# A change to a kernel

A Trainium2 kernel in Tile. Each change is traced through the code before it is run; then its result is given, and at the end why.

## The inputs

From the reference program:

~~~python
D_MODEL = 1024
BATCH = 1
SEQ = 128
DEPTH = 2
DEC_BATCH = 1
DEC_SEQ = 256
PAST_LEN = 128
GRID_W = 64
MLA_HEADS = 6
MLA_NOPE = 64
MLA_ROPE = 32
MLA_QK = MLA_NOPE + MLA_ROPE
MLA_V = 64
Q_LORA = 256
KV_LORA = 128
NA_HEADS = 6
NA_HD = 64
NA_KR = 8
NA_KW = 16
DF_HEADS = 4
DF_HD = 64
DF_QK = 32
MLA_W = MLA_HEADS * MLA_V
NA_W = NA_HEADS * NA_HD
DF_W = DF_HEADS * DF_HD
MIX_W = MLA_W + NA_W + DF_W
SPLIT_SIZES = (Q_LORA, KV_LORA, MLA_ROPE, NA_W, NA_W, NA_W, DF_W, DF_W, DF_W)
IN_COLS = Q_LORA + KV_LORA + MLA_ROPE + 3 * NA_W + 3 * DF_W
D_FF = -(-8 * D_MODEL // (3 * 256)) * 256
ROPE_BASE = 10000.0
EPS = 1e-6
Q_BLOCK = 128
NEG = -1e30
kernel_name = 'hybrid_mla_natten_diff_dit_step'
~~~

The reference program's inputs, by name, type and shape:

~~~text
x_prompt: float32 [1, 128, 1024]
x_sample: float32 [1, 256, 1024]
cache_mla_ckv: float32 [1, 2, 128, 128]
cache_mla_krope: float32 [1, 2, 128, 32]
cache_na_k: float32 [1, 2, 6, 128, 64]
cache_na_v: float32 [1, 2, 6, 128, 64]
cache_df_k: float32 [1, 2, 4, 128, 64]
cache_df_v: float32 [1, 2, 4, 128, 64]
c: float32 [1, 1024]
c_ctx: float32 [1024]
w_mod: float32 [2, 1024, 6144]
b_mod: float32 [2, 6144]
g_mix: float32 [2, 1024]
w_in: float32 [2, 1024, 2336]
g_qa: float32 [2, 256]
w_uq: float32 [2, 256, 576]
g_kva: float32 [2, 128]
w_ukv: float32 [2, 128, 768]
g_mla_q: float32 [2, 96]
g_mla_k: float32 [2, 96]
g_na_q: float32 [2, 64]
g_na_k: float32 [2, 64]
na_rpb: float32 [2, 6, 15, 31]
g_df_q: float32 [2, 32]
g_df_k: float32 [2, 32]
df_lq1: float32 [2, 32]
df_lk1: float32 [2, 32]
df_lq2: float32 [2, 32]
df_lk2: float32 [2, 32]
g_df_sub: float32 [2, 64]
w_out: float32 [2, 1024, 1024]
g_ffn: float32 [2, 1024]
w_gate: float32 [2, 1024, 2816]
w_up: float32 [2, 1024, 2816]
w_down: float32 [2, 2816, 1024]
~~~

## The kernel

This version passes the check below. Parts that the changes do not touch are left out, as marked.

~~~python
import math
from contextlib import ExitStack
import numpy as np
import concourse.bass as bass
import concourse.tile as tile
from concourse import mybir
from concourse._compat import with_exitstack
F32 = mybir.dt.float32
F32R = mybir.dt.float32r
AF = mybir.ActivationFunctionType
ALU = mybir.AluOpType
AX = mybir.AxisListType
P = 128
DM = 1024
KD = DM // P
NT = 384
NL = 256
# ... lines 18 to 23 left out
GRID_W = 64
CHUNKS = ((0, 416), (416, 384), (800, 384), (1184, 384), (1568, 512), (2080, 256))
PC_BMOD, PC_GMIX, PC_GFFN, PC_GQA, PC_GKVA, PC_NAQ, PC_NAK, PC_SUB, PC_MQ, PC_MK, PC_W = (
    0, 48, 56, 64, 66, 67, 68, 69, 70, 71, 72)
PR_MQ, PR_MK, PR_NAK, PR_DQ, PR_DK, PR_KVA, PR_L, PR_W = 0, 96, 192, 256, 288, 320, 448, 576
CA_CKV, CA_KR, CA_NAK, CA_NAV, CA_DFK, CA_DFV, CA_W = 0, 128, 160, 544, 928, 1184, 1440
KEY0 = {"P": 0, 0: 128, 1: 256, 2: 384}
@with_exitstack
def trunk(ctx: ExitStack, tc, xT_d, cv_d, pcol_d, prow_d, cache_d, dfk_d, rope_d, bias_d, ident_d,
          w_mod, w_in, w_uq, w_ukv, w_out, w_gate, w_up, w_down, yT_d, new_d):
    nc = tc.nc
    PSUM = bass.MemoryType.PSUM
    cst = ctx.enter_context(tc.tile_pool(name="cst", bufs=1))
    act = ctx.enter_context(tc.tile_pool(name="act", bufs=1))
    par = ctx.enter_context(tc.tile_pool(name="par", bufs=1))
    raw = ctx.enter_context(tc.tile_pool(name="raw", bufs=3))
    wsp = ctx.enter_context(tc.tile_pool(name="wsp", bufs=3))
    sm = ctx.enter_context(tc.tile_pool(name="sm", bufs=4))
    ps_m = ctx.enter_context(tc.tile_pool(name="ps_m", bufs=1, space=PSUM))
    cnt = [0]
    def nm(s):
        cnt[0] += 1
        return f"{s}_{cnt[0]}"
    def bank(pool, tag):
        return pool.tile([P, 512], F32, tag=tag, name=nm(tag))
    pools = {}
    def phase(name, **tags):
        if "es" in pools:
            pools["es"].close()
            pools.clear()
        pools["es"] = e = ExitStack()
        for t, n in tags.items():
            pools[t] = e.enter_context(tc.tile_pool(name=f"ps_{name}_{t}", bufs=n, space=PSUM))
    def acc(tag="a"):
        return bank(pools[tag], tag)
    def small(n):
        return sm.tile([P, 16], F32, tag="small", name=nm("small"), bufs=32)[:, :n]
    def tps():
        return bank(pools["t"], "t")
# ... lines 63 to 74 left out
    ident = cst.tile([P, P], F32, name="ident")
# ... lines 76 to 80 left out
    def load(src, shape):
        r = raw.tile([P, 2048], F32, tag="raw", name=nm("raw"))
        n = 1
        for s in shape:
            n *= s
        v = r[:, :n]
        if len(shape) == 2:
            v = v.rearrange("p (a b) -> p a b", a=shape[0])
        nc.sync.dma_start(v, src)
        return v
    def split(src, shape):
        a, b = shape
        hi = wsp.tile([P, 1024], F32R, tag="wh", name=nm("wh"))[:, :a * b].rearrange("p (a b) -> p a b", a=a)
        lo = wsp.tile([P, 1024], F32R, tag="wl", name=nm("wl"))[:, :a * b].rearrange("p (a b) -> p a b", a=a)
        nc.scalar.activation(hi, src, AF.Copy)
        nc.vector.tensor_tensor(lo, src, hi.bitcast(F32), op=ALU.subtract)
        return hi, lo
    w_order, w_ready, w_next = [], {}, [0]
    raws = {}
    def w_raw(key, src, shape):
        if key not in raws:
            raws[key] = load(src, shape)
# ... lines 103 to 113 stand in the diff
                        for sub, ww in ((0, w),) if w is not None else ((0, w_gate), (1, w_up)):
                            w_order.append(((name, l, mb + m, sub), (name, l, mb, sub),
                                            ww[l, :, mb * P:(mb + 2) * P].rearrange("(k p) c -> p k c", p=P), [KD, 256],
                                            slice(0, KD), slice(m * P, (m + 1) * P), (KD, P)))
            for m in range(KD):
                for kb in range(0, KF, 11):
# ... lines 120 to 123 left out
    def w_get(*key, ahead=2):
        want = next(i for i, o in enumerate(w_order) if o[0] == key)
        while w_next[0] <= min(want + ahead, len(w_order) - 1):
            k, rk, src, rs, ks, cs, shape = w_order[w_next[0]]
            r = w_raw(rk, src, rs)
            w_ready[k] = split(r[:, ks, cs], shape)
            w_next[0] += 1
        return w_ready.pop(key)
    def mm3(out, sh, sl, mh, ml, first, last):
        nc.tensor.matmul(out, sh, mh, start=first, stop=False)
        nc.tensor.matmul(out, sh, ml, start=False, stop=False)
        nc.tensor.matmul(out, sl, mh, start=False, stop=last)
    mods = [cst.tile([P, 48, 2], F32, name=f"mod{l}") for l in range(DEPTH)]
    aff = [cst.tile([P, 2, KD, 2], F32, name=f"aff{l}") for l in range(DEPTH)]
# ... lines 138 to 149 stand in the diff
                for i in range(2):
                    nc.sync.dma_start(t[:, i], w_mod[l, kb * P:(kb + 2) * P, cols[2 * i]:cols[2 * i] + 512].rearrange("(k p) c -> p k c", p=P))
                ws = [[t[:, g // 2, k, (g % 2) * n:(g % 2) * n + n] for g in range(4)] for k in range(2)]
            for k in range(kn):
                for g in range(4):
                    nc.tensor.matmul(pm[32 * g:32 * g + 32, :n], sv[:, kb + k, :], ws[k][g],
                                     start=(kb + k == 0), stop=(kb + k == KD - 1), tile_position=(0, 32 * g))
            yield
        ev = sm.tile([P, 512], F32, tag="mev", name=nm("mev"), bufs=1)
        nc.scalar.activation(ev[:, :n], pm[:, :n], AF.Copy)
        nb = n // P
        pt = tps().rearrange("p (b r) -> p b r", r=P)
        for b in range(nb):
            nc.tensor.transpose(pt[:, b, :], ev[:, b * P:(b + 1) * P], ident)
        for g in range(4):
            c0 = cols[g] // P
            nc.vector.tensor_tensor(
# ... lines 167 to 174 stand in the diff
    def mod_steps(n):
        while n > 0 and mod_q:
            try:
                next(mod_q[0])
                n -= 1
            except StopIteration:
                mod_q.pop(0)
    def mod_until(gen):
        while gen in mod_q:
            mod_steps(1)
    def mod_aff(l, i, k0, k1):
        c0, g0 = (8, PC_GMIX) if i == 0 else (32, PC_GFFN)
        nc.vector.scalar_tensor_tensor(
            aff[l][:, i, k0:k1], mods[l][:, c0 + k0:c0 + k1, :], 1.0,
            pcol[l][:, g0 + k0:g0 + k1].unsqueeze(2).to_broadcast([P, k1 - k0, 2]), op0=ALU.add, op1=ALU.mult)
    STREAMS = ((0, NL, 0), (NL, NT, 1))
    def norm_add(st, k):
        sq = sm.tile([P, NT], F32, tag="row", name=nm("sq"), bufs=6)
        nc.scalar.activation(sq, xT[:, k, :], AF.Square)
        if k == 0:
            st["acc"] = sq
        elif k < KD - 1:
# ... lines 197 to 209 stand in the diff
        nc.gpsimd.tensor_tensor(rs, ms, mhalf[:, :3], op=ALU.pow)
# ... lines 211 to 219 stand in the diff
            nc.vector.tensor_tensor(t, xT[:, k, :], bc, op=ALU.mult)
            for a, b, v in STREAMS:
                nc.vector.tensor_scalar(t[:, a:b], t[:, a:b], aff[l][:, 0, k, v:v + 1],
                                        mods[l][:, k, v:v + 1], op0=ALU.mult, op1=ALU.add)
            nc.scalar.activation(hh[:, k, :], t, AF.Copy)
            nc.vector.tensor_tensor(hl[:, k, :], t, hh[:, k, :].bitcast(F32), op=ALU.subtract)
# ... lines 226 to 240 left out
    def bc3(ap, n):
        return ap.unsqueeze(2).to_broadcast([P, ap.shape[1], n])
    def bcm(ap, n):
        return ap.unsqueeze(1).to_broadcast([P, n, ap.shape[1]])
# ... lines 245 to 251 left out
        nc.vector.tensor_tensor(out, out, tmp, op=ALU.add)
    w_plan()
    for l in range(DEPTH):
        pc = pcol[l]
        phase(f"in{l}", z=4, u=2, t=1)
        if l == 0:
            nst = {}
# ... lines 259 to 275 stand in the diff
        wk = es.enter_context(tc.tile_pool(name=f"wk{l}", bufs=2))
        def tok(n=576, dt=F32):
            return wk.tile([P, 576], dt, tag="tok", name=nm("tok"), bufs=6)[:, :n]
        def heads(ap, h):
            return ap.rearrange("p (h d) -> p h d", h=h)
# ... lines 281 to 295 stand in the diff
            g = prow[:, off:off + 32]
            nc.vector.tensor_tensor(tb[:, :, 0, :], rope[:, :, 0, :], bcm(g, 2), op=ALU.mult)
            t5, r5 = (v[:, :, 1, :].rearrange("p t (h s e) -> p t h s e", h=2, s=2) for v in (tb, rope))
            g4 = g.rearrange("p (h s e) -> p h s e", h=2, s=2)
            for s in range(2):
                nc.vector.tensor_tensor(t5[:, :, :, s, :], r5[:, :, :, s, :],
# ... lines 302 to 304 left out
        lp = sm.tile([P, 2, 32], F32, tag="lp", name=nm("lp"), bufs=1)
        lq = prow[:, PR_L:PR_L + 128].rearrange("p (a b c) -> p a b c", a=2, b=2)
        nc.vector.tensor_tensor(lp, lq[:, :, 0, :], lq[:, :, 1, :], op=ALU.mult)
        ls = small(2)
        nc.vector.tensor_reduce(ls, lp, axis=AX.X, op=ALU.add)
        le = small(2)
# ... lines 311 to 316 stand in the diff
        def pump(n):
# ... lines 318 to 327 stand in the diff
                    for k in range(2):
                        mm3(z[t][:, :n], hh[:, kb + k, s], hl[:, kb + k, s], wh[:, k, :], wl[:, k, :],
# ... lines 330 to 336 stand in the diff
        mskr = ws.tile([P, 4], F32, name=f"mskr{l}")
        nc.vector.tensor_copy(ckT[:, 0:P], cache[:, CA_CKV:CA_CKV + P])
        mla = [units(3, 96) for _ in range(2)]
        vm = ws.tile([P, 4, 6, 64], F32, name=f"vm{l}")
        def key_rope(i, src, tab):
            junk = wk.tile([P, 8, 32], F32, tag="rt", name=nm("rt"), bufs=3)
# ... lines 343 to 350 left out
        def done_a(t, z):
            ms = small(2)
            junk = tok()
            nc.scalar.activation(junk[:, 0:256], z[:, 0:256], AF.Square, scale=1.0 / 16, accum_out=ms[:, 0:1])
            nc.scalar.activation(junk[:, 256:384], z[:, 256:384], AF.Square, scale=128.0 ** -0.5, accum_out=ms[:, 1:2])
            rs = small(2)
# ... lines 357 to 367 left out
            def transposes():
                pt = tps()
                for j in range(3):
                    nc.tensor.transpose(pt[:, j * P:(j + 1) * P], n[:, j * P:(j + 1) * P], ident)
                for j in range(2):
                    nc.scalar.activation(cqT[:, j, t * P:(t + 1) * P], pt[:, j * P:(j + 1) * P], AF.Copy,
                                         scale=pc[:, PC_GQA + j:PC_GQA + j + 1])
                nc.scalar.activation(ckT[:, KEY0[t]:KEY0[t] + P], pt[:, 256:384], AF.Copy, scale=pc[:, PC_GKVA:PC_GKVA + 1])
            todo.append(transposes)
        def heads_T(which, n, c0, col):
            def half(j):
                pt = tps()[:96, :NT].rearrange("p (h t) -> p h t", h=3)
# ... lines 380 to 387 stand in the diff
            ms = small(6)
            for c in range(2):
                zq = acc("u")
                for k in range(2):
                    nc.tensor.matmul(zq[:, :288], cqT[:, k, s], wuq[:, k, c * 288:(c + 1) * 288], start=(k == 0), stop=(k == 1))
                junk = tok()
                nc.scalar.activation(junk[:, :288], zq[:, :288], AF.Square)
                nc.vector.tensor_reduce(ms[:, 3 * c:3 * c + 3], heads(junk[:, :288], 3), axis=AX.X, op=ALU.add)
                zz.append(zq)
# ... lines 397 to 412 stand in the diff
            zz = []
            ms = small(6)
            for c in range(2):
                zk = acc("u")
                nc.tensor.matmul(zk[:, :384], ckT[:, k0:k0 + P], wukv[:, c * 384:(c + 1) * 384], start=True, stop=True)
                zv = heads(zk[:, :384], 3)
                jv = heads(tok(192), 3)
                nc.scalar.activation(jv, zv[:, :, 0:64], AF.Square, scale=96.0 ** -0.5)
                nc.vector.tensor_reduce(ms[:, 3 * c:3 * c + 3], jv, axis=AX.X, op=ALU.add)
                nc.scalar.activation(vm[:, i, 3 * c:3 * c + 3, :], zv[:, :, 64:128], AF.Copy)
                zz.append(zv)
            rs = small(6)
            rsqrt(rs, ms, mskr[:, i:i + 1])
            n = heads(tok(), 6)
            for c in range(2):
# ... lines 428 to 440 stand in the diff
                nc.scalar.activation(junk, z[:, :384], AF.Square, scale=1.0 if which == 0 else 0.125)
                ms = small(6)
                nc.vector.tensor_reduce(ms, heads(junk, 6), axis=AX.X, op=ALU.add)
                rs = small(6)
                rsqrt(rs, ms, 64 * EPS if which == 0 else EPS)
                n = tok(384)
                nc.vector.tensor_tensor(heads(n, 6), heads(z[:, :384], 6), bc3(rs, 64), op=ALU.mult)
                if which == 1 and t == 2:
                    nk = tok(384)
                    nc.gpsimd.tensor_tensor(heads(nk, 6), heads(n, 6), bcm(prow[:, PR_NAK:PR_NAK + 64], 6), op=ALU.mult)
                    nc.gpsimd.dma_start(new_d[l, :, CA_NAK:CA_NAK + 384], nk)
                def transposes():
                    pt = tps()[:, :NT].rearrange("p (h t) -> p h t", h=3)
                    for j in range(3):
                        nc.tensor.transpose(pt[:, j, :], n[:, j * P:(j + 1) * P], ident)
                    if which == 0:
# ... lines 457 to 466 stand in the diff
                nc.gpsimd.dma_start(new_d[l, :, CA_NAV:CA_NAV + 384], vn[:, 3].rearrange("p h d -> p (h d)"))
        g1(3, done_nv, 2)
        dfo = []
        def done_d(t, z):
            if not dfo:
                pump(len(todo))
                dfo.append(ws.tile([P, 3, 16, 32], F32, tag="m2", name=nm("dfo")))
            junk = tok(512)
# ... lines 475 to 478 left out
            rs = small(16)
# ... lines 480 to 483 left out
            for i, (tb, off) in enumerate((("dq", PR_DQ), ("dk", PR_DK))):
                hs = slice(8 * i, 8 * i + 8)
                if t < 2:
                    tmp = wk.tile([P, 8, 32], F32, tag="rt", name=nm("rt"), bufs=3)
                    rot_into(dfo[0][:, t, hs, :], n[:, hs, :], 8, tabs[tb][:, t], tmp)
                else:
# ... lines 490 to 503 stand in the diff
        ol = act.tile([P, KD, NT], F32R, tag="hl", name=nm("ol"))
# ... lines 505 to 527 stand in the diff
            st = {}
            def lat(i, t):
                def s1():
                    if i == 0 and t == 0:
                        st["pT"] = [wk.tile([P, 3, NL], F32, tag="pT", name=nm("pT"), bufs=4) for _ in range(2)]
                        if biased:
                            st["bias"] = wk.tile([P, 2, 6, 64], F32, tag="bias", name=nm("bias"))
                            nc.sync.dma_start(st["bias"], bias_d[l, :, h0:h0 + 2])
                    ps = acc("s")[:, :NT]
                    nc.tensor.matmul(ps, qs[i][:, t * P:(t + 1) * P], ks[i][:, 0:NT], start=True, stop=True)
                    if biased:
# ... lines 539 to 547 stand in the diff
                return s1, s2, None
            def own():
                def s1():
                    maps = []
                    for i in range(2):
                        if biased or i == 0:
# ... lines 554 to 562 stand in the diff
                def s3():
                    po = acc("o")
                    for b in range(3):
                        for i in range(2):
                            nc.tensor.matmul(po[64 * i:64 * i + 64, 0:NL], v[:, b, h0 + i, :], st["pT"][i][:, b, :],
                                             start=(b == 0), stop=(b == 2), tile_position=(0, 64 * i))
# ... lines 569 to 579 left out
        def df_unit(h):
            qd, kd = dfu[h] = units(2, P, F32R)
# ... lines 582 to 584 left out
            nc.scalar.activation(kd[:, :, 0:P], kc, AF.Copy)
            nc.vector.tensor_tensor(kd[64:, :, 0:P], kc[64:], kd[64:, :, 0:P].bitcast(F32), op=ALU.subtract)
            def tile_T(t):
                src = dfo[0][:, t].rearrange("p (i a) d -> p i a d", i=2)[:, :, 2 * h:2 * h + 2, :]
                sts = []
                for i in range(2):
# ... lines 591 to 597 stand in the diff
                def second():
                    pt = tps().rearrange("p (i a t) -> p i a t", i=2, a=2)
                    for i in range(2):
                        for a in range(2):
                            w = sts[i][:, a, 1 - i:5 - i, :].rearrange("p s d -> p (s d)")
                            nc.tensor.matmul(pt[:, i, a, :], w, identr, start=True, stop=True)
# ... lines 604 to 613 left out
        def df_steps(h):
            st = {}
            def part(t):
                nk = NT if t < 2 else P
                nb = nk // P
                def s1():
                    qd, kd = dfu[h]
                    while ready[h]:
                        pump(1)
# ... lines 623 to 645 stand in the diff
                def s3():
# ... lines 647 to 656 stand in the diff
                    rsqrt(rs, ms, EPS)
                    if h % 2 == 0:
# ... lines 659 to 665 stand in the diff
                            kt = 6 + h // 2
                            nc.scalar.activation(oh[:, kt, :], pt, AF.Copy, scale=subg)
                            nc.vector.scalar_tensor_tensor(ol[:, kt, :], pt, subg, oh[:, kt, :].bitcast(F32),
                                                           op0=ALU.mult, op1=ALU.subtract)
                        todo.append(last)
# ... lines 671 to 673 left out
        def mla_pair(j):
            hs = [2 * j, 2 * j + 1]
# ... lines 676 to 679 left out
        at = {}
        for j in range(2):
            mla_pair(j)
        at[len(steps)] = 0
        mla_pair(2)
        at[len(steps)] = 1
        na_pair(0)
        df_steps(0)
        at[len(steps)] = 2
        na_pair(1)
        df_steps(1)
        at[len(steps)] = 3
# ... lines 692 to 698 stand in the diff
                df_unit(at[i])
            if i < len(steps):
                steps[i][0]()
            if 2 <= i < len(steps) + 2:
                steps[i - 2][1]()
# ... lines 704 to 727 stand in the diff
        sh2 = mods[l][:, 24:32, :]
        nc.scalar.activation(fh[:, :, NT:], sh2, AF.Copy)
        nc.vector.tensor_tensor(fl[:, :, NT:], sh2, fh[:, :, NT:].bitcast(F32), op=ALU.subtract)
# ... lines 731 to 736 stand in the diff
                wh, wl = w_get("gu", l, m, sub)
                po = acc()
# ... lines 739 to 761 stand in the diff
            for kb in (0, 6, 11, 17):
                wh, wl = w_get("down", l, m, kb)
                for k in range(6 if kb in (0, 11) else 5):
                    mm3(po[:, :NT], wh[:, k, :], wl[:, k, :], uh[:, kb + k, :], ul[:, kb + k, :],
                        kb + k == 0, kb + k == KF - 1)
# ... lines 767 to 780 stand in the diff
def _bias_index():
    p = np.arange(P)
    half, cq = p // GRID_W, p % GRID_W
    u = np.arange(6)
    ck = np.arange(GRID_W)
# ... lines 786 to 800 left out
def kernel(**inputs):
# ... lines 802 to 814 left out
    prow = np.concatenate([a["g_mla_q"], a["g_mla_k"], a["g_na_k"], a["g_df_q"], a["g_df_k"], a["g_kva"],
# ... lines 816 to 820 left out
    cache = np.concatenate([a["cache_mla_ckv"][0].transpose(0, 2, 1), a["cache_mla_krope"][0],
# ... lines 822 to 825 left out
    bias = rpb[:, :, _bias_index()].transpose(0, 2, 1, 3, 4)
# ... lines 827 to 838 left out
    for n, v in feeds.items():
        v = np.ascontiguousarray(v)
        arrays[f"in_{n}"] = v
        args.append(nc.dram_tensor(f"in_{n}", v.shape, mybir.dt.from_np(v.dtype), kind="ExternalInput").ap())
    for n, s in outs.items():
        args.append(nc.dram_tensor(f"out_{n}", s, F32, kind="ExternalOutput").ap())
# ... lines 845 to 856 left out
~~~

## The check

Each version is built for the chip and then run in the instruction-level simulator with its race detector on. The run must end, and the outputs must be finite and agree with the reference within bounds. A version can fail by a data race, a semaphore race, a deadlock, NaN or inf, wrong values, a read of memory that it has not written, or a refusal by the build. The simulator fills memory that was never written with NaN and refuses most reads of bytes that still belong to an earlier tile. Tile gives a tile its slot at its first write; tiles of one tag take their slots in the order in which the code first writes them, while other ready work may be reordered; a deadlock over slots is found when the kernel is built. The race detector takes semaphore waits and drains, with what follows from them, as order. Queue order serves between TensorE's matmuls and transposes, except in the row-tile case below; on another engine it does not order a compute instruction's write after an earlier compute instruction's read, whatever the distance. It also counts as data races, when nothing orders them, two engines on one PSUM bank and 32-partition quadrant, reads included; two matmuls from different row tiles of one tiling mode into one bank and quadrant; and two Pool instructions in which different Q7 cores both read or both write the same 16 partitions, the cores being counted from each operand's start partition. A wait on an engine's compute instruction covers its earlier compute instructions. Most reads of SBUF or PSUM bytes last written under another tensor's name are refused, padding included.

## Change 1, to the kernel above

~~~diff
--- before.py
+++ after.py
@@ -103,11 +103,13 @@
         return raws[key]
     def w_plan():
         for l in range(DEPTH):
-            for c0, n in CHUNKS:
-                for kb in range(0, KD, 2):
-                    w_order.append((("in", l, c0, kb), ("in", l, c0, kb // 4),
-                                    w_in[l, kb // 4 * 512:(kb // 4 + 1) * 512, c0:c0 + n].rearrange("(k p) c -> p k c", p=P), [4, n],
-                                    slice(kb % 4, kb % 4 + 2), slice(0, n), (2, n)))
+            blocks = [(c0, n, kb) for c0, n in CHUNKS for kb in range(0, KD, 2)]
+            if l == 0:
+                blocks[2:6] = blocks[4:6] + blocks[2:4]
+            for c0, n, kb in blocks:
+                w_order.append((("in", l, c0, kb), ("in", l, c0, kb // 4),
+                                w_in[l, kb // 4 * 512:(kb // 4 + 1) * 512, c0:c0 + n].rearrange("(k p) c -> p k c", p=P), [4, n],
+                                slice(kb % 4, kb % 4 + 2), slice(0, n), (2, n)))
             for name, w, nt in (("out", w_out, KD), ("gu", None, KF)):
                 for mb in range(0, nt, 2):
                     for m in range(2):
@@ -138,12 +140,12 @@
     pcol = [cst.tile([P, PC_W], F32, name=f"pcol{l}") for l in range(DEPTH)]
     for l in range(DEPTH):
         nc.gpsimd.dma_start(pcol[l], pcol_d[l])
-    def mod_set(l, cols, n):
+    def mod_set(l, cols, n, pre=()):
         pm = bank(ps_m, "m")
         kn = 512 // n
         for kb in range(0, KD, kn):
             if kn == 1:
-                w = load(w_mod[l, kb * P:(kb + 1) * P, cols[0]:cols[0] + 2048], [2048])
+                w = pre[kb] if kb < len(pre) else load(mod_rows(l, kb, cols[0]), [2048])
                 ws = [[w[:, g * n:(g + 1) * n] for g in range(4)]]
             else:
                 t = raw.tile([P, 2, 2, 512], F32, tag="raw", name=nm("raw"))
@@ -167,8 +169,10 @@
                 mods[l][:, c0:c0 + nb, :], pt[:, :nb, 32 * g:32 * g + 2],
                 pcol[l][:, PC_BMOD + c0:PC_BMOD + c0 + nb].unsqueeze(2).to_broadcast([P, nb, 2]), op=ALU.add)
     mod_q = []
-    def mod_full(l, q):
-        yield from mod_set(l, [q * 2048 + g * 512 for g in range(4)], 512)
+    def mod_rows(l, kb, c0):
+        return w_mod[l, kb * P:(kb + 1) * P, c0:c0 + 2048]
+    def mod_full(l, q, pre=()):
+        yield from mod_set(l, [q * 2048 + g * 512 for g in range(4)], 512, pre)
         if q != 1:
             mod_aff(l, q // 2, 0, KD)
         yield
@@ -197,13 +201,12 @@
             nc.vector.tensor_tensor(st["acc"], st["acc"], sq, op=ALU.add)
         else:
             st["last"] = sq
-    def norm_rstd(st, tag, fill=lambda n: None):
+    def norm_rstd(st, tag):
         pm = acc(tag)
         for i, sq in enumerate((st["acc"], st["last"])):
             for t in range(3):
                 nc.tensor.matmul(pm[:, t:t + 1], sq[:, t * P:(t + 1) * P], ones[:, 0:1],
                                  start=(i == 0 and t == 0), stop=(i == 1 and t == 2))
-            fill(1)
         ms = small(3)
         nc.vector.tensor_scalar(ms, pm[:, :3], 1.0 / DM, EPS, op0=ALU.mult, op1=ALU.add)
         rs = small(3)
@@ -211,9 +214,10 @@
         dg = sm.tile([P, 3, P], F32, tag="row", name=nm("dg"), bufs=6)
         for t in range(3):
             nc.vector.tensor_scalar(dg[:, t, :], ident, rs[:, t:t + 1], None, op0=ALU.mult)
+        yield
         bc = acc(tag)
         nc.tensor.matmul(bc[:, :NT], ones, dg, start=True, stop=True)
-        return bc[:, :NT]
+        yield bc[:, :NT]
     def norm_apply(l, bc, hh, hl, k0, k1):
         for k in range(k0, k1):
             t = sm.tile([P, NT], F32, tag="row", name=nm("nt"), bufs=6)
@@ -259,17 +263,29 @@
             for k in range(KD):
                 norm_add(nst, k)
             bc1s = sm.tile([P, NT], F32, tag="row", name="bc1s", bufs=6)
-            nc.scalar.activation(bc1s, norm_rstd(nst, "u"), AF.Copy)
+            nc.scalar.activation(bc1s, list(norm_rstd(nst, "u"))[1], AF.Copy)
             hh = act.tile([P, KD, NT], F32R, tag="hh", name=nm("hh"))
             hl = act.tile([P, KD, NT], F32R, tag="hl", name=nm("hl"))
+            z0 = {}
             for h in range(2):
                 for _ in mod_set(0, [h * 512, h * 512 + 256, 1024 + h * 512, 1024 + h * 512 + 256], 256):
                     pass
                 mod_aff(0, 0, 4 * h, 4 * h + 4)
                 norm_apply(0, bc1s, hh, hl, 4 * h, 4 * h + 4)
-            mod_gens = {}
+                if h == 0:
+                    for ci in range(2):
+                        c0, n = CHUNKS[ci]
+                        z0[ci] = [acc("z" if ci == 0 or t == 0 else "u") for t in range(3)]
+                        for kb in (0, 2):
+                            wh, wl = w_get("in", 0, c0, kb, ahead=1 if (ci, kb) < (1, 2) else 0)
+                            for t in range(3):
+                                for k in range(2):
+                                    s = slice(t * P, (t + 1) * P)
+                                    mm3(z0[ci][t][:, :n], hh[:, kb + k, s], hl[:, kb + k, s], wh[:, k, :], wl[:, k, :],
+                                        kb + k == 0, False)
+            mod_gens, early = {}, []
             for key in ((0, 1), (0, 2), (1, 0), (1, 1), (1, 2)):
-                mod_gens[key] = mod_full(*key)
+                mod_gens[key] = mod_full(*key, pre=early if key == (1, 1) else ())
                 mod_q.append(mod_gens[key])
         es = ExitStack()
         ws = es.enter_context(tc.tile_pool(name=f"ws{l}", bufs=1))
@@ -281,15 +297,16 @@
         def units(h, dims, dt=F32):
             return (ws.tile([P, 3, NT], dt, tag="qu", name=nm("qu"), bufs=3)[:dims, :h, :],
                     ws.tile([P, 3, 512], dt, tag="ku", name=nm("ku"), bufs=3)[:dims, :h, :])
+        dma = nc.sync if l == 0 else nc.gpsimd
         cache = ws.tile([P, 160], F32, name=f"cache{l}")
-        nc.gpsimd.dma_start(cache, cache_d[l, :, 0:160])
+        dma.dma_start(cache, cache_d[l, :, 0:160])
         prow = par.tile([P, PR_W], F32, tag="prow", name=nm("prow"))
         nc.gpsimd.dma_start(prow, prow_d[l:l + 1, :].to_broadcast([P, PR_W]))
         wuq = ws.tile([P, 2, 576], F32, tag="m1", name=nm("wuq"))
-        nc.gpsimd.dma_start(wuq, w_uq[l].rearrange("(k p) c -> p k c", p=P))
+        dma.dma_start(wuq, w_uq[l].rearrange("(k p) c -> p k c", p=P))
         m2 = ws.tile([P, 1536], F32, tag="m2", name=nm("m2"))
         wukv = m2[:, 768:]
-        nc.gpsimd.dma_start(wukv, w_ukv[l])
+        dma.dma_start(wukv, w_ukv[l])
         tabs = {}
         for name, off in (("mq", PR_MQ + 64), ("mk", PR_MK + 64), ("dq", PR_DQ), ("dk", PR_DK)):
             tb = par.tile([P, 2, 2, 32], F32, tag="tab" + name, name=nm("tab"))
@@ -311,6 +328,8 @@
         nc.scalar.activation(le, ls, AF.Exp)
         lam = par.tile([P, 1], F32, tag="lam", name=nm("lam"))
         nc.vector.tensor_scalar(lam, le[:, 0:1], le[:, 1:2], lam_init, op0=ALU.subtract, op1=ALU.add)
+        nlam = par.tile([P, 1], F32, tag="nlam", name=nm("nlam"))
+        nc.vector.tensor_scalar(nlam, lam, -1.0, None, op0=ALU.mult)
         subg = par.tile([P, 1], F32, tag="subg", name=nm("subg"))
         nc.vector.tensor_scalar(subg, pc[:, PC_SUB:PC_SUB + 1], 1.0 - lam_init, None, op0=ALU.mult)
         todo = []
@@ -318,10 +337,12 @@
             for _ in range(n):
                 if todo:
                     todo.pop(0)()
-        def g1(ci, done, n_pump):
+        slot = [0]
+        def g1(ci, done, every, most=100):
             c0, n = CHUNKS[ci]
-            z = [acc("z") for _ in range(3)]
-            for kb in range(0, KD, 2):
+            begun = l == 0 and ci < 2
+            z = z0[ci] if begun else [acc("z") for _ in range(3)]
+            for kb in range(4 if begun else 0, KD, 2):
                 wh, wl = w_get("in", l, c0, kb)
                 for t in range(3):
                     s = slice(t * P, (t + 1) * P)
@@ -330,7 +351,10 @@
                             kb + k == 0, kb + k == KD - 1)
                     if kb == KD - 2:
                         done(t, z[t])
-                pump(n_pump)
+                    slot[0] += 1
+                    if slot[0] % every == 0 and most:
+                        pump(1)
+                        most -= 1
         cqT = m2[:, :768].rearrange("p (k t) -> p k t", k=2)
         ckT = ws.tile([P, 512], F32, name=f"ckT{l}")
         krt = ws.tile([P, 4, 32], F32, name=f"krt{l}")
@@ -380,8 +404,7 @@
                 for h in range(3):
                     nc.tensor.transpose(pt[:, h, :], n[:, 3 * j + h, :], ident)
                 nc.scalar.activation(mla[j][which][:, :, c0:c0 + P], pt, AF.Copy, scale=col[:96, :])
-            todo.append(lambda: half(0))
-            todo.append(lambda: half(1))
+            todo[1:1] = [lambda: half(0), lambda: half(1)]
         def up_q(t):
             s = slice(t * P, (t + 1) * P)
             zz = []
@@ -397,16 +420,17 @@
             rs = small(6)
             rsqrt(rs, ms, 96 * EPS)
             n = heads(tok(), 6)
+            tail = n[:, :, 64:96]
+            tmp, tmp2 = (wk.tile([P, 8, 32], F32, tag="rt", name=nm("rt"), bufs=3)[:, :6, :] for _ in range(2))
             for c in range(2):
-                nc.vector.tensor_tensor(n[:, 3 * c:3 * c + 3, :], heads(zz[c][:, :288], 3), bc3(rs[:, 3 * c:3 * c + 3], 96), op=ALU.mult)
-            tail = n[:, :, 64:96]
+                hs = slice(3 * c, 3 * c + 3)
+                zv = heads(zz[c][:, :288], 3)
+                nc.vector.tensor_tensor(n[:, hs, 0:64], zv[:, :, 0:64], bc3(rs[:, hs], 64), op=ALU.mult)
+                nc.vector.tensor_tensor(tmp2[:, hs, :], zv[:, :, 64:96], bc3(rs[:, hs], 32), op=ALU.mult)
             if t < 2:
-                tmp = wk.tile([P, 8, 32], F32, tag="rt", name=nm("rt"), bufs=3)[:, :6, :]
-                tmp2 = wk.tile([P, 8, 32], F32, tag="rt", name=nm("rt"), bufs=3)[:, :6, :]
-                nc.gpsimd.tensor_copy(tmp2, tail)
                 rot_into(tail, tmp2, 6, tabs["mq"][:, t], tmp)
             else:
-                nc.vector.tensor_tensor(tail, tail, bcm(prow[:, PR_MQ + 64:PR_MQ + 96], 6), op=ALU.mult)
+                nc.vector.tensor_tensor(tail, tmp2, bcm(prow[:, PR_MQ + 64:PR_MQ + 96], 6), op=ALU.mult)
             heads_T(0, n, t * P, pc[:, PC_MQ:PC_MQ + 1])
         def up_kv(i):
             k0 = KEY0["P"] if i == 0 else KEY0[i - 1]
@@ -428,13 +452,13 @@
                 nc.vector.tensor_tensor(n[:, 3 * c:3 * c + 3, 0:64], zz[c][:, :, 0:64], bc3(rs[:, 3 * c:3 * c + 3], 64), op=ALU.mult)
             nc.vector.tensor_tensor(n[:, :, 64:96], bcm(krt[:, i, :], 6), bc3(rs, 32), op=ALU.mult)
             heads_T(1, n, k0, pc[:, PC_MK:PC_MK + 1])
-        g1(0, done_a, 0)
-        todo += [lambda: up_kv(0), lambda: up_q(0), lambda: up_kv(1), lambda: up_q(1), lambda: up_kv(2),
-                 lambda: up_q(2), lambda: up_kv(3)]
+        g1(0, done_a, 100)
+        for f, i in ((up_kv, 0), (up_q, 0), (up_kv, 1), (up_q, 1), (up_kv, 2), (up_q, 2), (up_kv, 3)):
+            todo += [lambda f=f, i=i: f(i), lambda: None]
         qTn, kTn = units(3, P)
         vn = ws.tile([P, 4, 6, 64], F32, name=f"vn{l}")
-        nc.gpsimd.dma_start(kTn[:, :, 0:P], cache_d[l, :, CA_NAK:CA_NAK + 384].rearrange("p (a b) -> p a b", a=3))
-        nc.gpsimd.dma_start(vn[:, 0].rearrange("p h d -> p (h d)"), cache_d[l, :, CA_NAV:CA_NAV + 384])
+        dma.dma_start(kTn[:, :, 0:P], cache_d[l, :, CA_NAK:CA_NAK + 384].rearrange("p (a b) -> p a b", a=3))
+        dma.dma_start(vn[:, 0].rearrange("p h d -> p (h d)"), cache_d[l, :, CA_NAV:CA_NAV + 384])
         def done_n(which):
             def done(t, z):
                 junk = tok(384)
@@ -457,10 +481,10 @@
                         nc.scalar.activation(qTn[:, :, t * P:(t + 1) * P], pt, AF.Copy, scale=pc[:, PC_NAQ:PC_NAQ + 1])
                     else:
                         nc.scalar.activation(kTn[:, :, KEY0[t]:KEY0[t] + P], pt, AF.Copy, scale=pc[:, PC_NAK:PC_NAK + 1])
-                todo.append(transposes)
+                todo.insert(min(t + 1, len(todo)), transposes)
             return done
-        g1(1, done_n(0), 1)
-        g1(2, done_n(1), 1)
+        g1(1, done_n(0), 1 if l == 0 else 2, 3 if l == 0 else 100)
+        g1(2, done_n(1), 2)
         def done_nv(t, z):
             nc.scalar.activation(vn[:, 1 + t].rearrange("p h d -> p (h d)"), z[:, :384], AF.Copy)
             if t == 2:
@@ -490,14 +514,14 @@
                     nc.vector.tensor_tensor(dfo[0][:, t, hs, :], n[:, hs, :], bcm(prow[:, off:off + 32], 8), op=ALU.mult)
             if t == 2:
                 nc.gpsimd.dma_start(new_d[l, :, CA_DFK:CA_DFK + 256], dfo[0][:, t, 8:16, :].rearrange("p h d -> p (h d)"))
-        g1(4, done_d, 2)
+        g1(4, done_d, 1)
         vd = ws.tile([P, 4, 4, 64], F32, tag="m1", name=nm("vd"))
         nc.gpsimd.dma_start(vd[:, 0].rearrange("p h d -> p (h d)"), cache_d[l, :, CA_DFV - 256:CA_DFV])
         def done_dv(t, z):
             nc.scalar.activation(vd[:, 1 + t].rearrange("p h d -> p (h d)"), z[:, :256], AF.Copy)
             if t == 2:
                 nc.gpsimd.dma_start(new_d[l, :, CA_DFV:CA_DFV + 256], vd[:, 3].rearrange("p h d -> p (h d)"))
-        g1(5, done_dv, 2)
+        g1(5, done_dv, 1)
         pump(len(todo))
         phase(f"at{l}", s=3, o=2, t=2)
         oh = act.tile([P, KD, NT], F32R, tag="hh", name=nm("oh"))
@@ -505,23 +529,25 @@
         def softmax(maps):
             n = sum(ps.shape[1] for ps in maps)
             nk = maps[0].shape[2]
-            mx = small(n)
-            e = wk.tile([P, NT], F32, tag="e", name=nm("e"), bufs=5)[:, :n * nk].rearrange("p (n k) -> p n k", n=n)
-            su = small(n)
-            i = 0
+            mx, su, r = small(n), small(n), small(n)
+            es_ = []
             for ps in maps:
+                i = len(es_)
                 nc.vector.tensor_reduce(mx[:, i:i + ps.shape[1]], ps, axis=AX.X, op=ALU.max, negate=True)
+                if nk == NT or i == 0:
+                    e = wk.tile([P, NT], F32, tag="e", name=nm("e"), bufs=5)
                 for j in range(ps.shape[1]):
-                    nc.scalar.activation(e[:, i, :], ps[:, j, :], AF.Exp, bias=mx[:, i:i + 1], accum_out=su[:, i:i + 1])
-                    i += 1
-            r = small(n)
+                    i = len(es_)
+                    es_.append(e if nk == NT else e[:, i * nk:(i + 1) * nk])
+                    nc.scalar.activation(es_[i], ps[:, j, :], AF.Exp, bias=mx[:, i:i + 1], accum_out=su[:, i:i + 1])
             nc.vector.reciprocal(r, su)
-            return e, r
+            return es_, su, r
         def blocks_T(e):
-            n = e.shape[1] // P
-            pt = tps()[:, :n * P].rearrange("p (b t) -> p b t", t=P)
-            for b in range(n):
-                nc.tensor.transpose(pt[:, b, :], e[:, b * P:(b + 1) * P], ident)
+            if not isinstance(e, list):
+                e = [e[:, b:b + P] for b in range(0, e.shape[1], P)]
+            pt = tps()[:, :len(e) * P].rearrange("p (b t) -> p b t", t=P)
+            for b, x in enumerate(e):
+                nc.tensor.transpose(pt[:, b, :], x, ident)
             return pt
         steps = []
         def pair_steps(kt, qs, ks, v, h0, biased):
@@ -539,9 +565,11 @@
                         u0 = 2 - 2 * t
                         nc.vector.tensor_tensor(ps[:, P:NT], ps[:, P:NT],
                                                 st["bias"][:, i, u0:u0 + 4, :].rearrange("p u c -> p (u c)"), op=ALU.add)
-                    e, r = softmax([ps.unsqueeze(1)])
-                    e = e[:, 0, :]
-                    nc.vector.tensor_scalar(e, e, r, None, op0=ALU.mult)
+                    (e,), _, r = softmax([ps.unsqueeze(1)])
+                    if t == 1:
+                        nc.gpsimd.tensor_tensor(e, e, r.to_broadcast([P, NT]), op=ALU.mult)
+                    else:
+                        nc.vector.tensor_scalar(e, e, r, None, op0=ALU.mult)
                     st[i, t] = e
                 def s2():
                     nc.scalar.activation(st["pT"][i][:, :, t * P:(t + 1) * P], blocks_T(st[i, t]), AF.Copy)
@@ -554,9 +582,9 @@
                             ps = acc("s")[:, :NL].rearrange("p (n k) -> p n k", n=2)
                             maps.append(ps[:, 0:1, :] if biased else ps)
                         nc.tensor.matmul(ps[:, 0 if biased else i, :], qs[i][:, NL:NT], ks[i][:, NT:512], start=True, stop=True)
-                    e, r = softmax(maps)
-                    nc.vector.tensor_tensor(e, e, bc3(r, P), op=ALU.mult)
-                    st["own"] = e.rearrange("p n k -> p (n k)")
+                    st["own"], _, r = softmax(maps)
+                    for i, e in enumerate(st["own"]):
+                        nc.vector.tensor_scalar(e, e, r[:, i:i + 1], None, op0=ALU.mult)
                 def s2():
                     st["pTc"] = wk.tile([P, 2, P], F32, tag="pTc", name=nm("pTc"))
                     nc.scalar.activation(st["pTc"], blocks_T(st["own"]), AF.Copy)
@@ -591,7 +619,7 @@
                     st = tok(320, F32R).rearrange("p (a s d) -> p a s d", a=2, s=5)
                     sb = src[:, i].unsqueeze(2).to_broadcast([P, 2, 2, 32])
                     nc.scalar.activation(st[:, :, 0:2, :], sb, AF.Copy)
-                    nc.vector.tensor_tensor(st[:, :, 2:4, :], sb, st[:, :, 0:2, :].bitcast(F32), op=ALU.subtract)
+                    nc.gpsimd.tensor_tensor(st[:, :, 2:4, :], sb, st[:, :, 0:2, :].bitcast(F32), op=ALU.subtract)
                     if i == 0:
                         nc.scalar.activation(st[:, :, 4, :], src[:, 0], AF.Copy)
                     sts.append(st)
@@ -623,23 +651,18 @@
                     if t == 0:
                         st["o"] = acc("o")[:, :192]
                     kr = slice(0, NT) if t < 2 else slice(NT, 512)
-                    ee = []
-                    if t < 2:
-                        for a in range(2):
-                            ps = acc("s")[:, :NT]
-                            nc.tensor.matmul(ps, qd[:, a, t * P:(t + 1) * P], kd[:, a, kr], start=True, stop=True)
-                            e, r = softmax([ps.unsqueeze(1)])
-                            ee.append((e[:, 0, :], r))
-                    else:
-                        ps = acc("s")[:, :NL].rearrange("p (n k) -> p n k", n=2)
-                        for a in range(2):
-                            nc.tensor.matmul(ps[:, a, :], qd[:, a, t * P:(t + 1) * P], kd[:, a, kr], start=True, stop=True)
-                        e, r = softmax([ps])
-                        ee = [(e[:, a, :], r[:, a:a + 1]) for a in range(2)]
-                    (e1, r1), (e2, r2) = ee
-                    nc.vector.tensor_scalar(e2, e2, r2, lam, op0=ALU.mult, op1=ALU.mult)
-                    nc.vector.scalar_tensor_tensor(e1, e1, r1, e2, op0=ALU.mult, op1=ALU.subtract)
+                    maps = []
+                    for a in range(2):
+                        if t < 2 or a == 0:
+                            ps = acc("s")[:, :NT if t < 2 else NL].rearrange("p (n k) -> p n k", k=nk)
+                            maps.append(ps)
+                        nc.tensor.matmul(ps[:, a if t == 2 else 0, :], qd[:, a, t * P:(t + 1) * P], kd[:, a, kr], start=True, stop=True)
+                    (e1, e2), su, r = softmax(maps)
+                    c = small(1)
+                    nc.vector.scalar_tensor_tensor(c, su[:, 0:1], nlam, r[:, 1:2], op0=ALU.mult, op1=ALU.mult)
+                    nc.vector.scalar_tensor_tensor(e1, e2, c, e1, op0=ALU.mult, op1=ALU.add)
                     st[t] = e1
+                    st["r", t] = r[:, 0:1]
                 def s2():
                     st["p", t] = wk.tile([P, 3, NL], F32, tag="pT", name=nm("pTd"), bufs=4)[:, :nb, :P]
                     nc.scalar.activation(st["p", t], blocks_T(st[t]), AF.Copy)
@@ -647,10 +670,13 @@
                     for b in range(nb):
                         nc.tensor.matmul(st["o"][:, t * 64:(t + 1) * 64], st["p", t][:, b, :], vd[:, b if t < 2 else 3, h, :],
                                          start=(b == 0), stop=(b == nb - 1))
+                    if t == 0:
+                        st["n"] = tok(192)
+                    nc.scalar.activation(st["n"][:, t * 64:(t + 1) * 64], st["o"][:, t * 64:(t + 1) * 64], AF.Copy, scale=st["r", t])
                     if t < 2:
                         return
                     junk = tok(192)
-                    nc.scalar.activation(junk, st["o"], AF.Square, scale=0.125)
+                    nc.scalar.activation(junk, st["n"], AF.Square, scale=0.125)
                     ms = small(3)
                     nc.vector.tensor_reduce(ms, heads(junk, 3), axis=AX.X, op=ALU.add)
                     rs = small(3)
@@ -659,7 +685,7 @@
                         outs[h // 2] = wk.tile([P, NT], F32, tag="e", name=nm("dn"), bufs=5)
                     n = outs[h // 2]
                     nc.vector.tensor_tensor(n.rearrange("p (t i d) -> p t i d", t=3, i=2)[:, :, h % 2, :],
-                                            heads(st["o"], 3), bc3(rs, 64), op=ALU.mult)
+                                            heads(st["n"], 3), bc3(rs, 64), op=ALU.mult)
                     if h % 2 == 1:
                         def last():
                             pt = blocks_T(n).rearrange("p b t -> p (b t)")
@@ -692,7 +718,15 @@
         na_pair(2)
         df_steps(2)
         df_steps(3)
-        n_mod = 27 if l == 0 else 12
+        n_mod = 18 if l == 0 else 15
+        head_start = {}
+        def out_part(m, po, k0, k1):
+            if m not in head_start:
+                head_start[m] = (po, w_get("out", l, m, 0, ahead=1))
+            po, (wh, wl) = head_start[m]
+            for k in range(k0, k1):
+                mm3(po[:, :NT], wh[:, k, :], wl[:, k, :], oh[:, k, :], ol[:, k, :], k == 0, k == KD - 1)
+            return po
         due = 0
         for i in range(len(steps) + 3):
             if i in at:
@@ -704,24 +738,27 @@
             pump(1)
             if 3 <= i and steps[i - 3][2]:
                 steps[i - 3][2]()
-            while due < n_mod * (i + 1) // len(steps):
+            while due < min(n_mod, n_mod * (i + 3) // len(steps)):
                 mod_steps(1)
                 due += 1
+            if i == len(steps) - 1:
+                mod_until(mod_gens[(l, 1)])
+                mod_until(mod_gens[(l, 2)])
+            if i == len(steps):
+                out_part(0, bank(ps_m, "m"), 0, 7)
+            if i == len(steps) + 1:
+                out_part(1, acc("o"), 0, 7)
         pump(len(todo))
-        mod_until(mod_gens[(l, 1)])
-        mod_until(mod_gens[(l, 2)])
         es.close()
-        phase(f"ff{l}", a=6, t=1)
         es = ExitStack()
         ff = es.enter_context(tc.tile_pool(name=f"ff{l}", bufs=1))
         fh = ff.tile([P, KD, NT + 2], F32R, name=f"fh{l}")
         fl = ff.tile([P, KD, NT + 2], F32R, name=f"fl{l}")
         nst = {}
         for m in range(KD):
-            wh, wl = w_get("out", l, m, 0)
-            po = acc()
-            for k in range(KD):
-                mm3(po[:, :NT], wh[:, k, :], wl[:, k, :], oh[:, k, :], ol[:, k, :], k == 0, k == KD - 1)
+            if m == 2:
+                phase(f"ff{l}", a=6, t=1)
+            po = out_part(m, None, 7, KD) if m < 2 else out_part(m, acc(), 0, KD)
             gated(l, m, po, 16)
             gain_split(l, m, fh, fl)
             norm_add(nst, m)
@@ -731,6 +768,7 @@
         rb = ff.tile([P, NT], F32, name=f"rb{l}")
         uh = ff.tile([P, KF, NT], F32R, name=f"uh{l}")
         ul = ff.tile([P, KF, NT], F32R, name=f"ul{l}")
+        waiting = []
         for m in range(KF):
             pos = []
             for sub in range(2):
@@ -739,23 +777,32 @@
                 for k in range(KD):
                     mm3(po[:, :NT + 2], wh[:, k, :], wl[:, k, :], fh[:, k, :], fl[:, k, :], k == 0, k == KD - 1)
                 pos.append(po)
+            waiting.append((m, pos))
             if m == 0:
-                nc.scalar.activation(rb, norm_rstd(nst, "a"), AF.Copy)
-            pp = []
-            for po in pos:
-                sc = small(2)
-                nc.vector.tensor_copy(sc, po[:, NT:NT + 2])
-                t = sm.tile([P, NT], F32, tag="row", name=nm("gt"), bufs=6)
-                nc.vector.tensor_tensor(t, po[:, :NT], rb, op=ALU.mult)
-                pp.append((t, sc))
-            (g, gs), (u, us) = pp
-            for a, b, v in STREAMS:
-                nc.scalar.activation(g[:, a:b], g[:, a:b], AF.Silu, bias=gs[:, v:v + 1])
-                nc.vector.scalar_tensor_tensor(u[:, a:b], u[:, a:b], us[:, v:v + 1], g[:, a:b], op0=ALU.add, op1=ALU.mult)
-            nc.scalar.activation(uh[:, m, :], u, AF.Copy)
-            nc.vector.tensor_tensor(ul[:, m, :], u, uh[:, m, :].bitcast(F32), op=ALU.subtract)
+                rstd = norm_rstd(nst, "a")
+                next(rstd)
+                continue
+            if m == 1:
+                nc.scalar.activation(rb, next(rstd), AF.Copy)
+            for mm, pos in waiting:
+                pp = []
+                for po in pos:
+                    sc = small(2)
+                    nc.vector.tensor_copy(sc, po[:, NT:NT + 2])
+                    t = sm.tile([P, NT], F32, tag="row", name=nm("gt"), bufs=6)
+                    nc.vector.tensor_tensor(t, po[:, :NT], rb, op=ALU.mult)
+                    pp.append((t, sc))
+                (g, gs), (u, us) = pp
+                for a, b, v in STREAMS:
+                    nc.scalar.activation(g[:, a:b], g[:, a:b], AF.Silu, bias=gs[:, v:v + 1])
+                    nc.vector.scalar_tensor_tensor(u[:, a:b], u[:, a:b], us[:, v:v + 1], g[:, a:b], op0=ALU.add, op1=ALU.mult)
+                nc.scalar.activation(uh[:, mm, :], u, AF.Copy)
+                nc.vector.tensor_tensor(ul[:, mm, :], u, uh[:, mm, :].bitcast(F32), op=ALU.subtract)
+            waiting = []
         if l + 1 < DEPTH:
-            mod_until(mod_gens[(l + 1, 0)])
+            for i in range(2):
+                early.append(act.tile([P, 2048], F32, tag=("hh", "hl")[i], name=nm("early")))
+                nc.gpsimd.dma_start(early[i], mod_rows(l + 1, i, 2048))
         nst = {}
         for m in range(KD):
             po = acc()
@@ -767,14 +814,20 @@
             gated(l, m, po, 40)
             if l + 1 < DEPTH:
                 norm_add(nst, m)
+                if m < 7:
+                    mod_steps(1 if m < 5 else 2)
             else:
                 nc.gpsimd.dma_start(yT_d[:, m, :], xT[:, m, :])
         if l + 1 < DEPTH:
+            assert mod_gens[(l + 1, 0)] not in mod_q[1:]
+            mod_steps(1)
+            rstd = norm_rstd(nst, "a")
+            next(rstd)
+            mod_steps(1)
+            bc = next(rstd)
+            mod_steps(1)
             hh = act.tile([P, KD, NT], F32R, tag="hh", name=nm("hh"))
             hl = act.tile([P, KD, NT], F32R, tag="hl", name=nm("hl"))
-            mod_steps(2)
-            bc = norm_rstd(nst, "a", mod_steps)
-            mod_steps(2)
             norm_apply(l + 1, bc, hh, hl, 0, KD)
         es.close()
     phase("end")
~~~

### Trace

1. Hunks in order.
 - `w_plan`: for l = 0 the "in" blocks are permuted; tags raw, wh, wl.
 - `mod_set`, `mod_rows`, `mod_full`: optional `pre` tiles.
 - `norm_rstd`: becomes a generator with two yields.
 - Layer 0 start: `z0` accumulators (4 z banks, 2 u banks) begun between the two `mod_set` halves.
 - `dma`: sync queue for layer 0 loads. `nlam`: new [P,1].
 - `g1`: pumps by `slot`, `every`, `most`; `todo` insert positions change; `up_q` uses `tmp2`.
 - `softmax`, `blocks_T`, `lat`, `own`, `df_steps`: lists of e tiles, scaling moved, `st["n"]` added.
 - Attention loop: n_mod 18/15, `mod_until` moved to i = len(steps)-1, `out_part(0, bank(ps_m, "m"), ...)`, `out_part(1, acc("o"), ...)`.
 - Feed-forward: `phase("ff")` moved to m = 2, `waiting`, `early` tiles, `mod_steps` placed in the down loop.

2. Weight order. The blocks start (0,0),(0,2),(0,4),(0,6),(416,0),(416,2). The assignment gives (0,0),(0,2),(416,0),(416,2),(0,4),(0,6),(416,4). The calls are `z0` ci 0 kb 0, 2, then ci 1 kb 0, 2, then `g1(0)` kb 4, 6: the same sequence. `ahead=1 if (ci, kb) < (1, 2) else 0` stops at index 3, so no raw half is left open across the second `mod_set`. Every popped key matches.

3. Do the `z0` banks block something? z holds 3 + 1 = 4 of 4; u holds 2 of 2, after pm and bc of `norm_rstd(nst, "u")` were read into `ms` and `bc1s`. Next users of u are `up_kv` and `up_q`. In `g1(0, done_a, 100)` there are 6 slots, so no pump. In `g1(1, ..., 1, 3)` kb = 4 gives three pumps, which take the three `transposes` of `done_a`; these use only t. `most` is then 0, so `up_kv(0)` first runs in `g1(2)`, after `done_n` has read the u banks. `g1` resumes with kb = 4, whose start flag `kb + k == 0` is false, and no other matmul writes those banks meanwhile. Closed.

4. `up_q`: `tmp2` is written for both c, all six heads, before `rot_into` or the text scaling reads it; n[:, :, 0:64] and the tail cover all 96 columns. PSUM is read by VectorE with one PSUM input. Fine.

5. Differential steps: c = su1 · (-lam) · r2, then e1 + c·e2, and the factor r1 is applied at the copy into `st["n"]`. That is r1·e1 - lam·r2·e2, since r1·su1 = 1. `c`, `nlam` and `st["r", t]` are all written first. `st["n"]` is filled for t = 0, 1, 2 before the square. The Pool multiplication in `lat` and the Pool subtract in `tile_T` have SBUF operands only. Fine.

6. The ps_m pool has `bufs=1`, and tag "m" now serves both `mod_set` and `out_part(0, ...)`. Question: is any `mod_set` bank open when `out_part(0, ...)` first writes? For `mod_full`, n = 512, so kn = 1, and the kb loop yields 8 times; `mod_full` then yields once more. A generator gives 9 successful `next` calls; the tenth raises StopIteration.

7. Layer 0: `mod_q` is (0,1),(0,2),(1,0),(1,1),(1,2). `while due < min(n_mod, n_mod * (i + 3) // len(steps))` reaches 18 by i = len(steps)-3. Calls 1 to 9 serve (0,1). Call 10 meets StopIteration, pops it, and takes the first step of (0,2). Call 18 is the ninth yield of (0,2). So (0,2) has done all its work, but it is still at `mod_q[0]`.

8. At i = len(steps)-1, `mod_until(mod_gens[(0, 1)])` does nothing. `mod_until(mod_gens[(0, 2)])` finds it in the queue and calls `mod_steps(1)`. Inside, `next(mod_q[0])` raises, and `mod_q.pop(0)` runs without `n -= 1`. The loop `while n > 0 and mod_q` then continues with n = 1 and calls `next` on (1,0). That generator runs `pm = bank(ps_m, "m")`, loads kb = 0 and issues four matmuls with start true. It yields with the accumulation open.

9. At i = len(steps), `out_part(0, bank(ps_m, "m"), 0, 7)` asks for a second tile of that tag. Its first matmul needs the only slot, which is released only after every access to the pm of (1,0). Those are the matmuls for kb = 1..7 and the copy to `ev`, coded as `mod_steps` in the down loop.

10. Could the scheduler run those first? The kb = 1 step's `load` takes a raw slot, coded after all the raw tiles of "gu" and of the first "down" weights. Raw slots (3) go in code order, and they free only when their splits into wh/wl (3 slots each) run. The wh/wl slots that the "gu" splits take free only when the "gu" matmuls run. These read `fh`, which `gain_split` produces after `gated(l, m, po, 16)`. For m = 0 that po is the very tile waiting for the slot. The chain is: out_part(0) waits for pm; pm waits for a raw slot; the raw slot waits for the gu matmuls; those wait for fh; fh waits for out_part(0). The circle closes with no exit.

11. Does an unseen line change the count? The body of `gated` is left out, but it first runs after this point in layer 0. The printed `g1`, `pump` and step code make no `mod_steps` call. For layer 1, 3 + 15 = 18 steps leave the queue empty after the pop, so the overrun is peculiar to layer 0.

12. Remaining places. Feed-forward bank count: two for m = 0, pm, two for m = 1, bc make 6 of 6, then released. `waiting` handles m = 0 and 1 together, then singly. `out_part(1)` uses the o pool, closed only at m = 2. `early` [P,2048] F32 takes 8 KiB against 8·384·4 = 12 KiB in hh/hl, and the old hh/hl are past their last reads. None of these fails on its own.

13. Weighing: the one-slot PSUM tag carries an open accumulation when the next tile of that tag must be written, and the release depends on that later tile's result. It does not depend on timing. The forecast is that the build will find a deadlock over slots in layer 0 at the start of the output projection.

Verdict before the run: it deadlocks (chance of passing: 4 in 100).

### Result

The version deadlocked.

~~~text
DeadlockException: Deadlock detected!
Tile early_1011_4686 (needed by I-4687, InstDMACopy from kernel.py::805) is waiting for a slot of tag 'hh' of pool 'act' (bufs=1); all of that tag's slots are held by oh_304_1451.
Tile early_1012_4688 (needed by I-4689, InstDMACopy from kernel.py::805) is waiting for a slot of tag 'hl' of pool 'act' (bufs=1); all of that tag's slots are held by ol_305_1452.
Tile m_721_2684 (needed by I-2685, InstMatmult from kernel.py::135) is waiting for a slot of tag 'm' of pool 'ps_m' (bufs=1); all of that tag's slots are held by m_716_2666.
Tile raw_779_3146 (needed by I-3147, InstDMACopy from kernel.py::89) is waiting for a slot of tag 'raw' of pool 'raw' (bufs=3); all of that tag's slots are held by raw_758_2993, raw_762_3036, raw_775_3115.
Tile wh_765_3042 (needed by I-3044, InstActivation from kernel.py::95) is waiting for a slot of tag 'wh' of pool 'wsp' (bufs=3); all of that tag's slots are held by wh_300_1391, wh_759_2995, wh_763_3038.
If the tiles on a line above must be live at the same time, raise bufs= for their tag or give some of them another tag.
  line 898, in kernel: with tile.TileContext(nc, schedule_with_timeline_sim=True) as tc:
~~~

## Trying a fix

Steps 7 to 10 found it: m_721_2684 is the bank of `out_part(0, ...)`, and m_716_2666 the open bank of (1,0); the raw, wh, hh and hl lines follow. `mod_until` must retire exhausted (0,2) without advancing its successor, so it should drain generators itself.

~~~diff
--- before.py
+++ after.py
@@ -186,5 +186,6 @@
     def mod_until(gen):
         while gen in mod_q:
-            mod_steps(1)
+            for _ in mod_q.pop(0):
+                pass
     def mod_aff(l, i, k0, k1):
         c0, g0 = (8, PC_GMIX) if i == 0 else (32, PC_GFFN)
~~~

After 18 steps (0,2) is popped with nothing left, and (1,0) stays unstarted, so `out_part(0, ...)` gets the bank. The down loop's nine steps finish (1,0); three more cover both `early` tiles before hh and hl return. Layer 1 has 6 + 9 = 15 steps left, which matches `n_mod`. The remaining risk is a race or slot circle in the feed-forward part that the first deadlock hid; the counts of banks and raw slots show none. Chance of passing: 85 in 100.

The patched version passed the check.

The run confirms that draining inside `mod_until` removes the deadlock and that no second fault stops this version; it was not run on a chip. The patch cures the fault for the check. (1,0) merely no longer begins before `out_part(0, ...)`, and nothing of the change is undone. `mod_steps` still runs on after a pop, which the later calls rely on. No run tested a single hunk alone.

## Why change 1 failed

The case is decided by the code's own loop together with a one-slot tag: a pop that does not lower `n` begins the next generator, and the bank that it opens is freed only by steps coded after its next user. Before the change the same run-on was harmless. `mod_set` was the only printed user of tag "m", so an early start of the next generator blocked no other tile.

On a chip. The build stops while the instructions are being ordered, so no program exists and nothing reaches a chip.

The trace in hindsight. Steps 6 to 10 decided it, and they hold.

Step 11 is false: "3 + 15 = 18 steps". In the failing code (1,0) already has one step, so the nine steps that the down loop asks for finish it and take one of (1,1); with three more that is 4, and 4 + 15 = 19. The last call pops (1,2) and empties the queue, so the conclusion for layer 1 stands. Eighteen is the patched version's count, with (1,2) then removed by `mod_until`.

The message settles the doubt whether the scheduler could finish (1,0) first. The trace named no second fault, and the run of the patched version showed none.

To carry over. Where a tile is first written between the steps of queued generators that use the same tag, count the `next` calls to each StopIteration and check whether a pop runs on into the following generator. If the generators left open there hold all of the tag's slots, and the steps that free them need that tile's result, the build deadlocks.
